# A change to a kernel

A Trainium2 kernel in raw Bass. Each change is traced through the code before it is run; then its result is given, and at the end why.

## The inputs

From the reference program:

~~~python
D_MODEL = 1024
BATCH = 1
SEQ = 256
DEPTH = 2
GDN_HEADS = 4
GDN_DK = 128
GDN_DV = 128
CONV_WIDTH = 4
GDN_CHUNK = 64
ATT_HEADS = 4
ATT_DH = 128
IDX_HEADS = 4
IDX_DH = 64
TOPK_MAX = 256
Q_BLOCK = 128
GLA_HEADS = 4
GLA_DK = D_MODEL // 2 // GLA_HEADS
GLA_DV = D_MODEL // GLA_HEADS
GLA_RANK = 16
GLA_TAU = 16.0
GLA_CHUNK = 64
N_GROUPS = 4
EXPERTS_PER_GROUP = 8
N_EXPERTS = N_GROUPS * EXPERTS_PER_GROUP
TOP_K_EXPERTS = 2
D_EXPERT = 512
MOE_BLOCK = 128
ROPE_THETA = 10000.0
EPS = 1e-6
GDN_QK = GDN_HEADS * GDN_DK
GDN_V = GDN_HEADS * GDN_DV
ATT_W = ATT_HEADS * ATT_DH
EVEN_SPLITS = [GDN_QK, GDN_QK, GDN_V, GDN_V, GDN_HEADS, GDN_HEADS,
               ATT_W, ATT_W, ATT_W, IDX_HEADS * IDX_DH, IDX_DH, IDX_HEADS]
EVEN_IN = int(sum(EVEN_SPLITS))
EVEN_MIX = GDN_V + ATT_W
ODD_SPLITS = [GLA_HEADS * GLA_DK, GLA_HEADS * GLA_DK, GLA_HEADS * GLA_DV,
              GLA_HEADS * GLA_DV, GLA_RANK]
ODD_IN = int(sum(ODD_SPLITS))
ODD_MIX = GLA_HEADS * GLA_DV
def setup_inputs(seed=0):
    out = dict(first_inputs(seed))
    for name, value in second_inputs(seed + 1).items():
        if name != "x":
            out[name + "_2"] = value
    return out
def setup_inputs(seed=0):
    import zlib
    import numpy as np
    out = dict(_drawn_inputs(seed))
    spreads = {}
    factors = {'norm_mix': 2.814,
     'gdn_dt_bias': 8.0,
     'gdn_out_norm': 6.363,
     'gla_b_gate2': 3.718,
     'gla_out_norm': 8.0,
     'router_group_b': 8.0,
     'router_exp_b': 5.638,
     'b_gate_2': 8.0,
     'b_forget_2': 64.0,
     'mla_q_norm_2': 8.0,
     'mla_kv_norm_2': 8.0,
     'conv_b_2': 5.904,
     'conv_ln_g_2': 7.117,
     'conv_ln_b_2': 8.0,
     'b_router_group_2': 8.0,
     'b_router_expert_2': 7.271}
    for name, (base, spread) in spreads.items():
        noise = np.random.default_rng([zlib.crc32(name.encode()), seed]).standard_normal(out[name].shape)
        drawn = base * np.exp(spread * noise) if base else spread * noise
        out[name] = jnp.asarray(drawn.astype(out[name].dtype))
    for name, factor in factors.items():
        out[name] = (out[name] * factor).astype(out[name].dtype)
    return out
~~~

## The kernel

This version passes the check below. Parts that the changes do not touch are left out, as marked.

~~~python
from contextlib import ExitStack
import concourse.bass as bass
import concourse.mybir as mybir
import numpy as np
ALU = mybir.AluOpType
ACT = mybir.ActivationFunctionType
F32 = mybir.dt.float32
I32 = mybir.dt.int32
U32 = mybir.dt.uint32
AX = mybir.AxisListType
P = 128
D = 1024
KD = D // P
S = 256
NT = S // P
H = 4
CH = 64
# ... lines 18 to 45 left out
    def rotation(half, heads, width, first=0):
# ... lines 47 to 59 left out
    half = np.zeros((P, 2, CH))
# ... lines 61 to 131 left out
    def skip(self, name, n=1):
        base, k = self.seen.setdefault(name, (0, 0))
        self.seen[name] = (base, k + n)
    def due(self, name, n=1):
        if self.loops:
            assert name in self.loops[-1][0] or n == 0, f"{name} in a loop"
        self.skip(name, n)
        return self.value(name)
# ... lines 140 to 172 left out
def build(nc, a, vec_at, vec_w, dense_at, out):
    ctx = ExitStack()
    with ctx:
        slab_words = NR * SLOT + vec_w + 2 * KD * S + 2 * S + 18517 + PART
        slab = ctx.enter_context(nc.sbuf_tensor("slab", [P, slab_words], F32))
        psum = ctx.enter_context(nc.psum_tensor("psum", [P, 8, 512], F32))
        sems = {n: ctx.enter_context(nc.semaphore(n)) for n in SIGNALS}
# ... lines 180 to 207 left out
        def v(name, *dims):
            at, n = vec_at[name]
            return view(VEC + at, *(dims or (n,)))
        ident, ones = v("ident"), v("ones")
        small = v("small")
        EPS6, EPS5, ONE, LQ, ZERO = (small[:, j:j + 1] for j in range(5))
        def banks(b, n, *dims):
            r = psum[:, b:b + n, :].rearrange("p a b -> p (a b)")
            m = int(np.prod(dims))
            r = r[:, 0:m]
            if len(dims) == 2:
                r = r.rearrange("p (a b) -> p a b", a=dims[0])
            if len(dims) == 3:
                r = r.rearrange("p (a b c) -> p a b c", a=dims[0], b=dims[1])
            return r
        def over(ap, *dims):
            return ap.unsqueeze(1).broadcast_to([ap.shape[0], *dims, ap.shape[-1]])
        def along(ap, n):
            return ap.unsqueeze(len(ap.shape)).broadcast_to([*ap.shape, n])
        mm = nc.tensor.matmul
        V, A = nc.vector, nc.scalar
# ... lines 229 to 280 left out
        def _(sp):
# ... lines 282 to 287 left out
            def wait_free(first, size, until, until_mod=0):
                own = range(first // 1024, (first + size) // 1024)
# ... lines 290 to 299 left out
            def fill(f, until, until_mod=0):
                first = after(at[0], SLOT)
                wait_free(first, SLOT, until, until_mod)
                src, n = f
                sp.dma_start(ring[:, first // SLOT, 0:n], src[:, 0:n]).then_inc(sems[f"slot{first // SLOT}"], 16)
# ... lines 305 to 380 left out
        PER = AO
        modc = view(PER, 48)
# ... lines 383 to 450 left out
        def pe_features(u, s, src, c0, first=None, width=512):
# ... lines 452 to 460 left out
        def pe_tokens(u, s, src, c0, n, tile, k=KD):
# ... lines 462 to 464 left out
        def act_unit(q, b, dst, func=ACT.Copy, n=512, shape=None, **kw):
            q.e.wait_ge(sems["unit_done"], q.due("unit_done"))
            src = psum[:, b % 4, 0:n]
            if shape is not None:
                src = src.rearrange("p (a b) -> p a b", a=shape)
            return A.activation(dst, src, func, **kw).then_inc(sems["lin_read"], 1)
        NSQ = view(A0 + 3200, KD, S)
        def act_squares(q, dst, wait=True):
            for b in range(KD // 2):
# ... lines 474 to 476 left out
                A.activation(dst[:, c, :], xT[:, c, :], ACT.Square, scale=D ** -0.5).then_inc(sems["sq_ready"], 1)
            act_root_table(q)
        def pe_square_sum(q, sq, bank, mean=False):
# ... lines 480 to 488 left out
        def act_root(q, dst, src):
            q.e.wait_ge(sems["moment_ready"], q.due("moment_ready"))
            A.activation(dst, src, ACT.Sqrt, bias=EPS6).then_inc(sems["root_ready"], 1)
# ... lines 492 to 494 left out
            V.reciprocal(rstd[:, 0, :], rstd[:, 0, :]).then_inc(sems["dve_step"], 1)
            q.e.wait_ge(sems["dve_step"], q.due("dve_step"))
# ... lines 497 to 500 left out
        def act_shift(q, dst, shift):
            for k in range(KD):
                q.e.wait_ge(sems["scaled_ready"], q.due("scaled_ready"))
                A.activation(dst[:, k, :], dst[:, k, :], ACT.Identity, bias=shift[:, k:k + 1]).then_inc(sems["norm_ready"], 1)
# ... lines 505 to 512 left out
        def pe_ada_columns(q, j, bank):
            q.e.wait_ge(sems["act_copied"], q.due("act_copied"))
# ... lines 515 to 520 left out
        def act_ada_rows(q, j, bank):
            q.e.wait_ge(sems["unit_done"], q.due("unit_done"))
            A.activation(ada_rows[:, j % 2, :], psum[:, bank, :], ACT.Copy).then_inc(sems["act_copied"], 1)
# ... lines 524 to 527 left out
        def pe_ada_need(q, n):
            if n > q.ada_read:
                q.e.wait_ge(sems["ada_read"], q.due("ada_read", n - q.ada_read))
                q.ada_read = n
# ... lines 532 to 539 left out
        def pe_ada_last(q):
            pe_ada_columns(q, q.ada - 1, q.ada_bank)
            q.ada_bank = None
        def pe_ada_end(q):
            pe_ada_last(q)
            pe_ada_need(q, q.ada)
        def act_ada(q, steps, b):
            for _ in range(steps):
                act_ada_rows(q, q.ada, b + q.ada % 2)
                if q.ada_bank is not None:
                    act_ada_columns(q, q.ada - 1, q.ada_bank)
                q.ada_bank = b + q.ada % 2
                q.ada += 1
        def act_ada_end(q):
            act_ada_columns(q, q.ada - 1, q.ada_bank)
            q.ada_bank = None
        def dve_ada(q, l, steps, first, last):
            q.e.wait_ge(sems["ada_read"], q.due("ada_read", steps))
            j = ADA * l + first // 4
            V.tensor_reduce(mod_raw[:, first:last], ada_parts(j, j + steps), AX.X, ALU.add).then_inc(sems["dve_step"], 1)
            q.e.wait_ge(sems["dve_step"], q.due("dve_step"))
            V.tensor_tensor(modc[:, first:last], mod_raw[:, first:last], v(f"ada_b{l}")[:, first:last], ALU.add).then_inc(sems["dve_step"], 1)
            q.e.wait_ge(sems["dve_step"], q.due("dve_step"))
# ... lines 563 to 568 left out
                V.tensor_scalar(acc, w[:, 0, :], silc[:, 0:1], None, ALU.mult).then_inc(sems["dve_step"], 1)
                for k in range(1, KD):
                    q.e.wait_ge(sems["dve_step"], q.due("dve_step"))
# ... lines 572 to 574 left out
                        ins.then_inc(sems["dve_step"], 1)
# ... lines 576 to 583 left out
        def act_mod_rows(q, bank):
            q.e.wait_ge(sems["mod_rows"], q.due("mod_rows"))
            A.activation(ada_rows, psum[:, bank:bank + 2, :], ACT.Copy).then_inc(sems["act_copied"], 1)
            q.skip("ada_columns")
        def pe_mod_columns(q, bank):
            q.e.wait_ge(sems["act_copied"], q.due("act_copied"))
            first = ident.rearrange("p (g r) -> p g r", r=32)[:, :, 0]
            for i in range(MODS // 4):
                for n in range(4):
                    ins = mm(psum[:, bank, 16 * i:16 * i + 16].rearrange("p (g n) -> p n g", n=4)[:, n, :],
                             ada_rows[:, i, P * n:P * n + P], first, start=True, stop=True, skip_group_check=True)
            ins.then_inc(sems["ada_columns"], 1)
# ... lines 596 to 602 stand in the diff
            q.e.wait_ge(sems["dve_step"], q.due("dve_step"))
        stats = view(PER + 192, NT, 4, 6)
        spread = view(PER + 240, NT, 2)
        invs, nmean = view(PER + 244, NT), view(PER + 246, NT)
        power = view(PER + 248, NT)
        ROOT2 = view(PER + 250, 1)
# ... lines 609 to 611 left out
        def gains(m):
            if m < 2:
                return coef, modc[:, 24:32]
# ... lines 615 to 619 left out
            V.tensor_tensor(w, w, along(gain, NG + E), ALU.mult).then_inc(sems["dve_step"], 1)
            q.e.wait_ge(sems["dve_step"], q.due("dve_step"))
# ... lines 622 to 626 left out
        def dve_router_weights2(q, m, bank):
            q.e.wait_ge(sems["weights_sum"], q.due("weights_sum"))
            ins = V.tensor_tensor(rbias, psum[:, bank, 0:36], v(BIAS[m]), ALU.add)
            if m >= 2:
                w = v(ROUTER[m], KD, NG + E)
                ins = V.scalar_tensor_tensor(out=w, in0=over(psum[:, bank, 36:72], KD), scalar=-1.0 / D, in1=w,
                                             op0=ALU.mult, op1=ALU.add)
            ins.then_inc(sems["weights_ready"], 1)
        def pe_turn_tokens(q, m, b, turn_banks, rbank):
# ... lines 636 to 639 left out
            for k in (2 * b, 2 * b + 1):
                for t in range(NT):
                    ins = nc.tensor.transpose(psum[:, turn_banks[b], S * t + P * (k % 2):S * t + P * (k % 2) + P],
                                              xT[:, k, P * t:P * t + P], ident)
# ... lines 644 to 661 left out
            q.e.wait_ge(sems["dve_step"], q.due("dve_step"))
            for t in range(NT):
                ins = V.bn_aggr(spread[:, t, :], stats[:, t].rearrange("p a b -> p (a b)"))
            ins.then_inc(sems["dve_step"], 1)
            q.e.wait_ge(sems["dve_step"], q.due("dve_step"))
            mean, var = spread[:, :, 0], spread[:, :, 1]
            if m < 2:
                V.tensor_tensor(power, mean, mean, ALU.mult).then_inc(sems["dve_step"], 1)
                q.e.wait_ge(sems["dve_step"], q.due("dve_step"))
# ... lines 671 to 676 left out
                ins.then_inc(sems["dve_step"], 1)
                q.e.wait_ge(sems["dve_step"], q.due("dve_step"))
# ... lines 679 to 681 left out
        def act_token_scales(q, m, turn_banks, rbank):
# ... lines 683 to 686 left out
            A.activation(raw[0:64 + NG + E, :], psum[0:64 + NG + E, rbank, 0:S], ACT.Copy).then_inc(sems["router_read"], 1)
# ... lines 688 to 697 left out
        def pe_out(q, m, src, early, late, out_banks, turn_banks, weights_at, scales=None):
# ... lines 699 to 741 left out
            dve_token_stats(q, 3, turn_banks).then_inc(sems["dve_step"], 1)
            dve_token_scales(q, m)
        class Attention:
# ... lines 745 to 749 left out
            def pe_logits(self, q, qk):
                for t in range(NT):
                    for j in (0, 2, 1, 3) if self.beside == 2 else range(H):
                        lhs, rhs = qk(j, t)
# ... lines 754 to 759 left out
                                       op0=ALU.mult, op1=op).then_inc(sems["dve_step"], 1)
                q.e.wait_ge(sems["dve_step"], q.due("dve_step"))
# ... lines 762 to 770 left out
                V.reciprocal(self.sums[:, t, :], self.sums[:, t, :]).then_inc(sems["dve_step"], 1)
                q.e.wait_ge(sems["dve_step"], q.due("dve_step"))
# ... lines 773 to 782 left out
            def act_turned(self, q):
                q.e.wait_ge(sems["turned"], q.due("turned"))
                A.activation(self.pT, banks(self.turn, 3, H, 3, P), ACT.Copy).then_inc(sems["turned_read"], 1)
            def pe_values(self, q, v_of, out_of):
                q.e.wait_ge(sems["turned_read"], q.due("turned_read"))
                for first in range(0, H, self.beside):
                    own = [list(self.order).index(h) for h in range(first, first + self.beside)]
# ... lines 790 to 803 left out
        cv = view(A0 + 3108, 12, S)
# ... lines 805 to 817 left out
        def dve_tables(q):
            inv = v("inv")
            V.tensor_copy(tab_f, tab_pos).then_inc(sems["dve_step"], 1)
            q.e.wait_ge(sems["dve_step"], q.due("dve_step"))
            for j, pos in ((0, 0), (1, 0), (2, 1)):
                V.tensor_scalar(tab_r, tab_f[:, pos, :], inv[:, j:j + 1], None, ALU.mult).then_inc(sems["dve_step"], 1)
                q.e.wait_ge(sems["dve_step"], q.due("dve_step"))
                V.tensor_scalar(tab_k, tab_r, 1.0 / TWO_PI, ROUND, ALU.mult, ALU.add).then_inc(sems["dve_step"], 1)
                q.e.wait_ge(sems["dve_step"], q.due("dve_step"))
                V.tensor_scalar(tab_k, tab_k, ROUND, None, ALU.subtract).then_inc(sems["dve_step"], 1)
                q.e.wait_ge(sems["dve_step"], q.due("dve_step"))
                V.scalar_tensor_tensor(out=tab_r, in0=tab_k, scalar=-C1, in1=tab_r, op0=ALU.mult, op1=ALU.add).then_inc(sems["dve_step"], 1)
                q.e.wait_ge(sems["dve_step"], q.due("dve_step"))
                V.scalar_tensor_tensor(out=tab_r, in0=tab_k, scalar=-C2, in1=tab_r, op0=ALU.mult, op1=ALU.add).then_inc(sems["dve_step"], 1)
                q.e.wait_ge(sems["dve_step"], q.due("dve_step"))
                V.tensor_scalar(tab_arg[:, j, 0, :], tab_r, PI, -PI, ALU.min, ALU.max)
                V.tensor_scalar(tab_r, tab_r, np.pi / 2, None, ALU.add).then_inc(sems["dve_step"], 1)
                q.e.wait_ge(sems["dve_step"], q.due("dve_step"))
                V.tensor_scalar(tab_k, tab_r, PI, -TWO_PI, ALU.is_gt, ALU.mult).then_inc(sems["dve_step"], 1)
                q.e.wait_ge(sems["dve_step"], q.due("dve_step"))
                V.tensor_tensor(tab_r, tab_r, tab_k, ALU.add).then_inc(sems["dve_step"], 1)
                q.e.wait_ge(sems["dve_step"], q.due("dve_step"))
                ins = V.tensor_scalar(tab_arg[:, j, 1, :], tab_r, PI, -PI, ALU.min, ALU.max)
                if j < 2:
                    ins.then_inc(sems["dve_step"], 1)
                    q.e.wait_ge(sems["dve_step"], q.due("dve_step"))
# ... lines 844 to 902 left out
        def act_even_in(q):
# ... lines 904 to 925 left out
            A.activation(mix[:, 4:8, :], banks(2, 2, H, S), ACT.Copy).then_inc(sems["attn_read"], 1)
# ... lines 927 to 932 left out
        def act_conv_silu(q, first, last):
            q.e.wait_ge(sems["conv_done"], q.due("conv_done"))
            A.activation(cv[:, first:last, :], cv[:, first:last, :], ACT.Silu).then_inc(sems["conv_silu"], 1)
# ... lines 936 to 948 left out
                    ins.then_inc(sems["dve_step"], 1)
                    q.e.wait_ge(sems["dve_step"], q.due("dve_step"))
# ... lines 951 to 967 left out
        def dve_rope(q, parts):
            q.e.wait_ge(sems["rot_ready"], q.due("rot_ready"))
            for i, (x, r, c, s, n) in enumerate(parts):
                V.tensor_tensor(t1[:, 0:n, :], r, over(s, n), ALU.mult)
                V.tensor_tensor(x, x, over(c, n), ALU.mult).then_inc(sems["dve_step"], 1)
                q.e.wait_ge(sems["dve_step"], q.due("dve_step"))
                ins = V.tensor_tensor(x, x, t1[:, 0:n, :], ALU.add)
                if i < len(parts) - 1:
                    ins.then_inc(sems["dve_step"], 1)
                    q.e.wait_ge(sems["dve_step"], q.due("dve_step"))
# ... lines 978 to 996 left out
                    V.tensor_scalar(score, relu[t][:, n, :], w, None, ALU.mult).then_inc(sems["dve_step"], 1)
                    q.e.wait_ge(sems["dve_step"], q.due("dve_step"))
                else:
                    V.scalar_tensor_tensor(out=score, in0=relu[t][:, n, :], scalar=w, in1=score,
                                           op0=ALU.mult, op1=ALU.add).then_inc(sems["dve_step"], 1)
                    q.e.wait_ge(sems["dve_step"], q.due("dve_step"))
# ... lines 1003 to 1005 left out
            ins.then_inc(sems["dve_step"], 1)
            q.e.wait_ge(sems["dve_step"], q.due("dve_step"))
            for n in range(TOPK // 8):
                V.max(best, work).then_inc(sems["dve_step"], 1)
                q.e.wait_ge(sems["dve_step"], q.due("dve_step"))
                V.match_replace(work, best, work, TAKEN).then_inc(sems["dve_step"], 1)
                q.e.wait_ge(sems["dve_step"], q.due("dve_step"))
            V.tensor_scalar(keep[:, t, :], work, (NEG + TAKEN) / 2, OFF, ALU.is_gt, ALU.mult).then_inc(sems["dve_step"], 1)
            q.e.wait_ge(sems["dve_step"], q.due("dve_step"))
            return V.tensor_tensor(keep[:, t, :], keep[:, t, :], causal, ALU.add)
        ADA_LATER = ADA_FIRST
        def dve_sparse(q):
# ... lines 1018 to 1027 left out
            for t in range(NT):
                sa.dve_max(q, t, over(keep[:, t, :], H))
# ... lines 1030 to 1040 left out
        TH = NT * H
        egrow = view(R0, H, S)
        decT = view(A0, TH, P)
        decN = view(A0 + 1024, TH, P)
        kd = view(R0 + 3072, 2, TH, P)
        nsq = view(W0, 2 * H, S)
        osq = view(R0 + 3072, 2 * H, S)
        kv = view(R0 + 5120, TH, 2 * P)
        Sst = [view(R0 + 7168, H, P), view(R0 + 1024, H, P)]
        vnew = view(R0 + 7680, H, P)
# ... lines 1051 to 1057 stand in the diff
        Ft, Ft2 = L4, Lt4
        beta, gl_, cN, lN, bg, dl0, dl1, g1, g2, g3, ea = (gsm[:, j, :] for j in range(11))
        def th(x, t, h):
            return x[:, t * H + h, :]
        def act_delta_norm(q):
            A.activation(nsq, cv[:, 0:8, :], ACT.Square).then_inc(sems["sq_ready"], 1)
# ... lines 1064 to 1074 left out
        def dve_gates(q):
            q.e.wait_ge(sems["lin_read"], q.due("lin_read", 3))
            V.tensor_copy(beta.rearrange("p (t h) -> p t h", t=NT), s12[:, :, 4:8])
            V.tensor_tensor(g1.rearrange("p (t h) -> p t h", t=NT), s12[:, :, 8:12], over(v("dt_bias"), NT), ALU.add).then_inc(sems["dve_step"], 1)
# ... lines 1079 to 1089 left out
        def dve_decay(q):
# ... lines 1091 to 1093 left out
            V.scalar_tensor_tensor(out=gl_.rearrange("p (t h) -> p t h", t=NT), in0=g1.rearrange("p (t h) -> p t h", t=NT),
                                   scalar=-1.0, in1=over(ea[:, 0:H], NT), op0=ALU.mult, op1=ALU.mult)\
                .then_inc(sems["gate_pre"], 1)
        def pe_decay(q):
            q.e.wait_ge(sems["gate_pre"], q.due("gate_pre", 2))
            q.e.wait_ge(sems["norms_read"], q.due("norms_read"))
            for t in range(NT):
                g = gl_[:, t * H:t * H + H]
                mm(psum[:, 6, t * H:t * H + H], v("cum64"), g, start=True, stop=True)
                mm(psum[:, 6, TH + t * H:TH + t * H + H], v("all64"), g, start=True, stop=True)
# ... lines 1104 to 1108 left out
        def dve_decay2(q):
            q.e.wait_ge(sems["cums_ready"], q.due("cums_ready"))
            V.tensor_copy(lN, psum[:, 6, TH:2 * TH])
            V.tensor_copy(cN, psum[:, 6, 0:TH]).then_inc(sems["dve_step"], 1)
# ... lines 1113 to 1119 left out
            V.tensor_tensor(lN, lN, cN, ALU.subtract).then_inc(sems["decay_pre"], 1)
        def act_decay(q):
            q.e.wait_ge(sems["decay_pre"], q.due("decay_pre"))
            A.activation(egrow, banks(4, 2, H, S), ACT.Exp)
            A.activation(decT, decT, ACT.Exp)
            A.activation(decN, decN, ACT.Exp, scale=-1.0)
            A.activation(bg, cN, ACT.Exp)
            A.activation(lN, lN, ACT.Exp).then_inc(sems["decay_ready"], 1)
        def dve_qk(q):
            q.e.wait_ge(sems["conv_silu"], q.due("conv_silu"))
            q.e.wait_ge(sems["rstd_ready"], q.due("rstd_ready"))
            V.tensor_tensor(cv[:, 0:8, :], cv[:, 0:8, :], nsq, ALU.mult).then_inc(sems["qkn_ready"], 1)
            q.e.wait_ge(sems["qkn_ready"], q.due("qkn_ready"))
        def dve_scales(q):
            q.e.wait_ge(sems["decay_ready"], q.due("decay_ready"))
            V.tensor_tensor(decT, decT, over(v("cum64"), TH), ALU.mult)
            V.tensor_tensor(decN, decN, over(v("low64"), TH), ALU.mult)
# ... lines 1137 to 1140 left out
        def pe_delta_values(q):
            q.e.wait_ge(sems["attn_read"], q.due("attn_read"))
            q.e.wait_ge(sems["conv_silu"], q.due("conv_silu", 2))
            for t in range(NT):
                for h in range(H):
                    ins = nc.tensor.transpose(psum[:, 2 + t, P * h:P * h + P], cv[:, 2 * H + h, P * t:P * t + P], ident)
            ins.then_inc(sems["values_turned"], 1)
        def dve_delta_values(q):
            q.e.wait_ge(sems["attn_read"], q.due("attn_read"))
            q.e.wait_ge(sems["values_turned"], q.due("values_turned"))
            for t in range(NT):
                for h in range(H):
                    j = t * H + h
                    ins = V.tensor_scalar(kv[:, j, P:2 * P], psum[:, 2 + t, P * h:P * h + P], beta[:, j:j + 1], None, ALU.mult)
            ins.then_inc(sems["kv_ready"], 1)
        def pe_qk(q):
            q.e.wait_ge(sems["qkn_ready"], q.due("qkn_ready"))
            for t in range(NT):
                for h in range(H):
                    k = cv[:, H + h, P * t:P * t + P]
                    mm(psum[:, t, P * h:P * h + P], k, k, start=True, stop=True)
            q.e.wait_ge(sems["decay_ready"], q.due("decay_ready"))
            for t in range(NT):
                for h in range(H):
                    c = slice(P * t, P * t + P)
                    k = cv[:, H + h, c]
                    mm(psum[:, 4 + t, P * h:P * h + P], k, cv[:, h, c], start=True, stop=True)
                    ins = nc.tensor.transpose(psum[:, 6 + t, P * h:P * h + P], k, ident)
            ins.then_inc(sems["qk_ready"], 1)
        def dve_mats(q):
            q.e.wait_ge(sems["qk_ready"], q.due("qk_ready"))
            for t in range(NT):
                for h in range(H):
                    j = t * H + h
# ... lines 1175 to 1182 stand in the diff
                for h in range(H):
                    j = t * H + h
                    ins = V.tensor_scalar(kv[:, j, 0:P], psum[:, 6 + t, P * h:P * h + P], bg[:, j:j + 1], None, ALU.mult)
            ins.then_inc(sems["kv_ready"], 1)
        def act_mats(q):
            q.e.wait_ge(sems["qk_ready"], q.due("qk_ready"))
            q.e.wait_ge(sems["scales_ready"], q.due("scales_ready"))
            for t in range(NT):
                for h in range(H):
                    j = t * H + h
                    for par, dl in enumerate((dl0, dl1)):
                        ins = A.activation(kd[:, par, j, :], psum[:, 6 + t, P * h:P * h + P], ACT.Copy, scale=dl[:, j:j + 1])
            ins.then_inc(sems["kv_read"], 1)
        def each(fn, b0):
# ... lines 1197 to 1202 stand in the diff
            pe_mod_rows(q, 0, 2)
            q.ada = q.ada_read = ADA
            q.e.wait_ge(sems["mats_ready"], q.due("mats_ready"))
            for j in range(TH):
                ins = nc.tensor.transpose(psum[:, j // H, P * (j % H):P * (j % H) + P], decN[:, j, :], ident)
# ... lines 1208 to 1287 stand in the diff
                    for h in range(H):
                        ins = mm(psum[:, 0, P * h:P * h + P], wT[:, t * H + h, :], Sst[par][:, h, :], start=True, stop=True)
                    ins.then_inc(sems["wstate_ready"], 1)
                q.e.wait_ge(sems["vnew_ready"], q.due("vnew_ready"))
                if c < NCH - 1:
# ... lines 1293 to 1301 stand in the diff
                        ins = mm(o[:, CH:P], Sst[par][:, h, :], cv[:, h, CH:P], start=False, stop=True, skip_group_check=True)
                else:
                    for h in range(H):
                        o = outs[:, h, CH * c:CH * c + CH]
                        mm(o, Sst[par][:, h, :], cv[:, h, CH * c:CH * c + CH], start=True, stop=False, skip_group_check=True)
                        ins = mm(o, vnew[:, h, :], decT[:, t * H + h, CH * par:CH * par + CH], start=False, stop=True,
                                 skip_group_check=True)
                if c > 0:
                    ins.then_inc(sems["scan_out"], 1)
                if c < NCH - 1:
                    q.e.wait_ge(sems["state_ready"], q.due("state_ready"))
            pe_ada_need(q, q.ada)
        def act_delta_ada(q):
# ... lines 1315 to 1328 stand in the diff
            V.tensor_copy(Sst[1], psum[:, 1, :].rearrange("p (a b) -> p a b", a=H)).then_inc(sems["state_ready"], 1)
            q.e.wait_ge(sems["state_ready"], q.due("state_ready"))
            for c in range(1, NCH):
                t, par = c // 2, c % 2
                r = slice(CH * par, CH * par + CH)
                q.e.wait_ge(sems["wstate_ready"], q.due("wstate_ready"))
                V.tensor_tensor(vnew[r], kv[r, t * H:t * H + H, P:2 * P],
                                psum[r, 0, :].rearrange("p (a b) -> p a b", a=H), ALU.subtract).then_inc(sems["vnew_ready"], 1)
                if c < NCH - 1:
                    q.e.wait_ge(sems["dstate_ready"], q.due("dstate_ready"))
                    for h in range(H):
                        ins = V.scalar_tensor_tensor(
                            out=Sst[1 - par][:, h, :], in0=Sst[par][:, h, :], scalar=egrow[:, h, CH * c + CH - 1:CH * c + CH],
# ... lines 1342 to 1352 left out
        def pe_head_rows(q, scales):
            q.e.wait_ge(sems["heads_scaled"], q.due("heads_scaled"))
            for h in range(H):
                ins = mm(banks(2, 2, H, S)[:, h, :], ident[:, 32 * h:32 * h + 1].broadcast_to([P, P]), scales, start=True, stop=True)
# ... lines 1357 to 1419 left out
        def pe_gla_in(q):
# ... lines 1421 to 1429 left out
            for j in range(2):
# ... lines 1431 to 1433 left out
                if j == 0:
                    q.e.wait_ge(sems["act_copied"], q.due("act_copied"))
# ... lines 1436 to 1443 left out
        def act_gla_in(q):
            q.e.wait_ge(sems["unit_done"], q.due("unit_done"))
            A.activation(glr, psum[:, 5, 0:S], ACT.Copy).then_inc(sems["act_copied"], 1)
# ... lines 1447 to 1468 left out
        def dve_gla_gates(q):
# ... lines 1470 to 1477 left out
            V.scalar_tensor_tensor(out=ek, in0=la, scalar=0.0, in1=eq, op0=ALU.min, op1=ALU.subtract).then_inc(sems["dve_step"], 1)
# ... lines 1479 to 1486 left out
            V.tensor_tensor(eq.rearrange("p h (c i) -> p (h c) i", i=CH), c, along(mid, CH), ALU.subtract).then_inc(sems["dve_step"], 1)
# ... lines 1488 to 1524 left out
        def act_gla_keys(q):
# ... lines 1526 to 1529 left out
            ins.then_inc(sems["act_copied"], 1)
        def dve_gla_att(q):
            q.e.wait_ge(sems["att_ready"], q.due("att_ready"))
            half = v("half", 2, CH)
            for t in range(NT):
                own = slice(t * H, t * H + H)
# ... lines 1536 to 1538 left out
        def pe_gla_scan(q):
            outs = banks(4, 4, 2 * H, S)
            for c in range(NCH):
# ... lines 1542 to 1549 left out
                if c == 0:
                    ins.then_inc(sems["scan_out"], 1)
                    q.e.wait_ge(sems["act_copied"], q.due("act_copied"))
# ... lines 1553 to 1754 left out
        def dve_windows(q, m):
            third, c3 = over(v("iota")[:, 0:3], TRI), counts[:, 2:]
            V.memset(sel[:, 0:2], 1.0)
            V.scalar_tensor_tensor(out=triples_of(key[:, 2:]), in0=triples_of(c3), scalar=4.0, in1=third, op0=ALU.mult, op1=ALU.subtract).then_inc(sems["dve_step"], 1)
# ... lines 1759 to 1778 left out
        def dve_window_gates(q):
            g4 = gate4.rearrange("p t (i g) -> p t i g", g=4)
            V.tensor_copy(g4[:, :, :, 1:], gates[:, :, 2:].rearrange("p t (i g) -> p t i g", g=3))
            V.tensor_tensor(spot[:, :, 2:], gates[:, :, 2:], over(sel[:, 2:], NT), ALU.mult).then_inc(sems["dve_step"], 1)
# ... lines 1783 to 1950 left out
        def act_pass(q, m, kind, pair=False, last=False):
# ... lines 1952 to 1959 left out
            A.activation(hidT[:, 0:f // P, :], banks(0, 1, f // P, P), ACT.Copy).then_inc(sems["hidT_ready"], 1)
            q.e.wait_ge(sems["unit_done"], q.due("unit_done", down))
            A.activation(ysl[:, 0:512], psum[:, 2, :], ACT.Copy).then_inc(sems["half_ready"], 1)
# ... lines 1963 to 2065 left out
        def dve_finish(q, m, kind):
# ... lines 2067 to 2087 left out
            if m < 2:
                gain, dst, done = (coef, hT, "scaled_ready") if m == 0 else (v("final"), xT, "norm_ready")
# ... lines 2090 to 2092 left out
            else:
                for b in range(4):
                    x = xT[:, 2 * b:2 * b + 2, :]
                    V.tensor_tensor(x, x, over(scale, 2), ALU.mult).then_inc(sems["dve_step"], 1)
                    q.e.wait_ge(sems["dve_step"], q.due("dve_step"))
                    V.tensor_tensor(x, x, over(centre, 2), ALU.add).then_inc(sems["scaled_ready"], 1)
# ... lines 2099 to 2119 left out
        def dve_experts(q, m, kind):
# ... lines 2121 to 2123 left out
            if m >= 2:
                q.e.wait_ge(sems["rows_read"], q.due("rows_read"))
                V.tensor_tensor(xT, xT, over(rstd[:, 0, :], KD), ALU.subtract).then_inc(sems["dve_step"], 1)
# ... lines 2127 to 2143 left out
        def pe_over(pe, m, src, fc, gates_turned, first_read, results_read):
# ... lines 2145 to 2147 left out
            with pe.If(pe.value_load(flags[0:1, m:m + 1]) > WIN):
# ... lines 2149 to 2151 left out
                mm(psum[:, 0, 0:P], v("zeros"), ident, start=True, stop=True).then_inc(over_sem(m, "used"), 1)
# ... lines 2153 to 2209 left out
        def pool_over(pool, m, fc):
            kind, l = (1, m) if fc == 4 else (2, m - 2)
            pair, triples = a[f"pairs{kind}"][l], a[f"triples{kind}"][l]
            def bring(dst, src):
                pool.dma_start(dst, src).then_inc(over_sem(m, "loaded"), 16)
            pool.wait_ge(sems["windows_ready"], m + 1)
            with pool.If(pool.value_load(flags[0:1, m:m + 1]) > WIN):
                for e in range(2):
                    for f in range(fc):
                        pool.wait_ge(over_sem(m, "used"), e * fc + (f + 1))
                        for j in range(2):
                            for s in range(4):
                                if kind == 1:
                                    src = pair[2 * j + s // 2].rearrange("p (k n) -> p k n", k=KD)
                                    first = 4 * e + 2 * (s % 2)
                                    bring(over_w13[:, j, 2 * s:2 * s + 2], src[:, first:first + 2, P * f:P * f + P])
                                else:
                                    src = pair[s // 2].rearrange("p (k n) -> p k n", k=KD)
# ... lines 2228 to 2262 left out
        def act_moe(q, m, kind, turn_banks, rbank):
# ... lines 2264 to 2266 left out
            if m >= 2:
                q.e.wait_ge(sems["rows_ready"], q.due("rows_ready"))
                A.activation(rstd, psum[:, 1, :].rearrange("p (a b) -> p a b", a=2), ACT.Copy).then_inc(sems["rows_read"], 1)
# ... lines 2270 to 2362 left out
        def act_mix2_in(q):
# ... lines 2364 to 2367 left out
            A.activation(cq, banks(2, 1, 2, S), ACT.Copy).then_inc(sems["lin_read"], 1)
# ... lines 2369 to 2463 left out
        def dve_variance(q, n, total, squares):
# ... lines 2465 to 2469 left out
            V.tensor_tensor(stat[:, 1, :], squares, lnt, ALU.subtract).then_inc(sems["var_ready"], 1)
# ... lines 2471 to 2473 left out
        def dve_centre(q, x, n):
            V.tensor_tensor(x, x, over(stat[:, 0, :], n), ALU.subtract).then_inc(sems["dve_step"], 1)
# ... lines 2476 to 2497 left out
        def dve_rotate(q):
            q.e.wait_ge(sems["rot_ready"], q.due("rot_ready"))
            for n, x in enumerate((qm, km)):
                V.tensor_tensor(mt[0:96, n], banks(4 + 2 * n, 2, H, S)[0:96], over(sinM[0:96], H), ALU.mult)
                V.tensor_tensor(x[0:96], x[0:96], over(cosM[0:96], H), ALU.mult).then_inc(sems["dve_step"], 1)
# ... lines 2503 to 2521 left out
        def act_branch(q, branch):
            q.e.wait_ge(sems["attn_ready"], q.due("attn_ready"))
            A.activation(ys[:, 2 * branch:2 * branch + 2, :], banks(0, 1, 2, S), ACT.Copy).then_inc(sems["attn_read"], 1)
# ... lines 2525 to 2560 left out
        def dve_sb(q):
            q.e.wait_ge(sems["sb_pre"], q.due("sb_pre"))
            z = banks(0, 4, H, 512)[:, :, 0:3 * P]
            V.scalar_tensor_tensor(out=sz, in0=z, scalar=CH ** -0.5, in1=over(v("strict"), H), op0=ALU.mult, op1=ALU.add).then_inc(sems["dve_step"], 1)
# ... lines 2565 to 2584 left out
        def dve_forget(q, l):
            q.e.wait_ge(sems["lin_read"], q.due("lin_read", 5))
            V.tensor_tensor(lf, lf, over(w2("b_forget_2", l), NT), ALU.add).then_inc(sems["dve_step"], 1)
            q.e.wait_ge(sems["dve_step"], q.due("dve_step"))
            V.scalar_tensor_tensor(out=lfa, in0=lf, scalar=-1.0, in1=lf, op0=ALU.mult, op1=ALU.max).then_inc(sems["act_arg"], 1)
        def dve_forget2(q):
            q.e.wait_ge(sems["act_done"], q.due("act_done"))
            V.scalar_tensor_tensor(out=lfb, in0=lf, scalar=0.0, in1=lfa, op0=ALU.min, op1=ALU.subtract).then_inc(sems["fox_gate"], 1)
# ... lines 2593 to 2867 left out
~~~

## The check

Each version is built for the chip and then run in the instruction-level simulator with its race detector on. The run must end, and the outputs must be finite and agree with the reference within bounds. A version can fail by a data race, a semaphore race, a deadlock, NaN or inf, wrong values, a read of memory that it has not written, or a refusal by the build. The simulator fills memory that was never written with NaN and refuses most reads of bytes that still belong to an earlier tile. The race detector takes semaphore waits and drains, with what follows from them, as order. Queue order serves between TensorE's matmuls and transposes, except in the row-tile case below; on another engine it does not order a compute instruction's write after an earlier compute instruction's read, whatever the distance. It also counts as data races, when nothing orders them, two engines on one PSUM bank and 32-partition quadrant, reads included; two matmuls from different row tiles of one tiling mode into one bank and quadrant; and two Pool instructions in which different Q7 cores both read or both write the same 16 partitions, the cores being counted from each operand's start partition. A wait on an engine's compute instruction covers its earlier compute instructions. Most reads of SBUF or PSUM bytes last written under another tensor's name are refused, padding included.

## Change 1, to the kernel above

~~~diff
--- before.py
+++ after.py
@@ -596,7 +596,7 @@
         def dve_mod(q, l, bank):
             q.skip("ada_columns", ADA_FIRST)
             q.e.wait_ge(sems["ada_columns"], q.due("ada_columns"))
-            V.tensor_tensor(modc[:, 16:48], psum[:, bank, 0:32], v(f"ada_b{l}")[:, 16:48], ALU.add)
+            return V.tensor_tensor(modc[:, 16:48], psum[:, bank, 0:32], v(f"ada_b{l}")[:, 16:48], ALU.add)
         def dve_coef(q, half, gain):
             V.scalar_tensor_tensor(out=coef, in0=modc[:, 24 * half + 8:24 * half + 16], scalar=1.0, in1=gain,
                                    op0=ALU.add, op1=ALU.mult).then_inc(sems["dve_step"], 1)
@@ -1051,7 +1051,7 @@
         Pt = view(HO, TH, P)
         Lt = view(HO + 1024, TH, P)
         Em = view(A0 + 2048, TH, P)
-        wT = Em
+        wT = blkN = Em
         L2, Lt2 = view(R0 + 1024, TH, P), view(R0 + 2048, TH, P)
         L4, Lt4 = decN, Lt
         L8, Fm = L2, Lt2
@@ -1175,8 +1175,9 @@
                     ins = V.scalar_tensor_tensor(out=th(decN, t, h), in0=psum[:, t, P * h:P * h + P], scalar=beta[:, j:j + 1],
                                                  in1=th(decN, t, h), op0=ALU.mult, op1=ALU.mult)
             ins.then_inc(sems["mats_ready"], 1)
+            q.e.wait_ge(sems["mats_ready"], q.due("mats_ready"))
+            V.tensor_tensor(blkN, decN, over(v("blk16"), TH), ALU.mult)
             V.tensor_tensor(decT, banks(4, 2, TH, P), decT, ALU.mult)
-            V.tensor_tensor(cv[:, 0:H, :], cv[:, 0:H, :], egrow, ALU.mult)
         def dve_keys(q):
             q.e.wait_ge(sems["kv_read"], q.due("kv_read"))
             for t in range(NT):
@@ -1197,6 +1198,11 @@
             for j in range(TH):
                 lhs, rhs = fn(j)
                 ins = mm(psum[:, b0 + j // H, P * (j % H):P * (j % H) + P], lhs, rhs, start=True, stop=True)
+            return ins
+        HALVES = (range(0, H), range(H, TH))
+        def pe_wide(lhs, own):
+            for j in own:
+                ins = mm(psum[:, 4 + j // 2, 256 * (j % 2):256 * (j % 2) + 256], lhs[:, j, :], kv[:, j, :], start=True, stop=True)
             return ins
         def pe_inverse(q):
             q.e.wait_ge(sems["kv_ready"], q.due("kv_ready"))
@@ -1208,80 +1214,84 @@
             ins.then_inc(sems["tri_ready"], 1)
             pe_mod_columns(q, 2)
             q.e.wait_ge(sems["tri_read"], q.due("tri_read"))
-            each(lambda j: (Lt[:, j, :], decN[:, j, :]), 0)
-            each(lambda j: (decN[:, j, :], Lt[:, j, :]), 2).then_inc(sems["tri_ready"], 1)
+            each(lambda j: (Lt[:, j, :], blkN[:, j, :]), 0)
+            q.e.wait_ge(sems["tri_read"], q.due("tri_read"))
+            each(lambda j: (blkN[:, j, :], Lt[:, j, :]), 2).then_inc(sems["tri_ready"], 1)
+            q.e.wait_ge(sems["tri_read"], q.due("tri_read"))
+            q.e.wait_ge(sems["act_copied"], q.due("act_copied"))
+            each(lambda j: (Lt2[:, j, :], L2[:, j, :]), 0)
+            each(lambda j: (L2[:, j, :], Lt2[:, j, :]), 2)
+            each(lambda j: (L2[:, j, :], Pt[:, j, :]), 4).then_inc(sems["tri_ready"], 1)
             q.e.wait_ge(sems["kv_ready"], q.due("kv_ready"))
             pe_ada(q, 1, 6)
             q.e.wait_ge(sems["tri_read"], q.due("tri_read"))
-            each(lambda j: (Lt2[:, j, :], L2[:, j, :]), 0)
-            each(lambda j: (L2[:, j, :], Lt2[:, j, :]), 2)
-            each(lambda j: (L2[:, j, :], Pt[:, j, :]), 4).then_inc(sems["tri_ready"], 1)
+            q.e.wait_ge(sems["act_copied"], q.due("act_copied"))
+            each(lambda j: (Lt4[:, j, :], L4[:, j, :]), 0)
+            q.e.wait_ge(sems["tri_read"], q.due("tri_read"))
+            each(lambda j: (L4[:, j, :], Pt[:, j, :]), 4).then_inc(sems["tri_ready"], 1)
             pe_ada(q, 1, 6)
             q.e.wait_ge(sems["tri_read"], q.due("tri_read"))
-            each(lambda j: (Lt4[:, j, :], L4[:, j, :]), 0)
-            each(lambda j: (L4[:, j, :], Pt[:, j, :]), 4).then_inc(sems["tri_ready"], 1)
+            q.e.wait_ge(sems["act_copied"], q.due("act_copied"))
+            each(lambda j: (L8[:, j, :], Pt[:, j, :]), 4).then_inc(sems["tri_ready"], 1)
             pe_ada_last(q)
-            q.e.wait_ge(sems["tri_read"], q.due("tri_read"))
-            each(lambda j: (L8[:, j, :], Pt[:, j, :]), 4).then_inc(sems["tri_ready"], 1)
-            pe_ada_need(q, q.ada)
             q.e.wait_ge(sems["tri_read"], q.due("tri_read"))
             each(lambda j: (Em[:, j, :], Pt[:, j, :]), 0)
             each(lambda j: (Pt[:, j, :], Em[:, j, :]), 2)
-            for j in range(TH):
-                ins = mm(psum[:, 4 + j // 2, 256 * (j % 2):256 * (j % 2) + 256], Pt[:, j, :], kv[:, j, :], start=True, stop=True)
-            ins.then_inc(sems["tri_ready"], 1)
-            q.e.wait_ge(sems["tri_read"], q.due("tri_read", 2))
+            pe_ada_need(q, q.ada)
+            pe_wide(Pt, range(TH)).then_inc(sems["tri_ready"], 1)
+            q.e.wait_ge(sems["tri_read"], q.due("tri_read"))
             each(lambda j: (Fm[:, j, :], Ft[:, j, :]), 0)
-            for j in range(TH):
-                ins = mm(psum[:, 4 + j // 2, 256 * (j % 2):256 * (j % 2) + 256], Ft[:, j, :], kv[:, j, :], start=True, stop=True)
-            ins.then_inc(sems["tri_ready"], 1)
+            q.e.wait_ge(sems["act_copied"], q.due("act_copied"))
+            for half in HALVES:
+                pe_wide(Ft, half).then_inc(sems["tri_ready"], 1)
             pe_ada(q, 1, 2)
-            q.e.wait_ge(sems["tri_read"], q.due("tri_read"))
-            for j in range(TH):
-                ins = mm(psum[:, 4 + j // 2, 256 * (j % 2):256 * (j % 2) + 256], Ft2[:, j, :], kv[:, j, :], start=True, stop=True)
-            ins.then_inc(sems["tri_ready"], 1)
+            q.e.wait_ge(sems["act_copied"], q.due("act_copied"))
+            for half in HALVES:
+                q.e.wait_ge(sems["tri_read"], q.due("tri_read"))
+                pe_wide(Ft2, half).then_inc(sems["tri_ready"], 1)
             pe_ada(q, 1, 2)
-            q.e.wait_ge(sems["tri_read"], q.due("tri_read"))
-            for j in range(TH):
-                ins = nc.tensor.transpose(psum[:, j // H, P * (j % H):P * (j % H) + P], kv[:, j, 0:P], ident)
-            ins.then_inc(sems["tri_ready"], 1)
-            q.e.wait_ge(sems["tri_read"], q.due("tri_read"))
+            for half in HALVES:
+                q.e.wait_ge(sems["tri_read"], q.due("tri_read"))
+                for j in half:
+                    ins = nc.tensor.transpose(psum[:, j // H, P * (j % H):P * (j % H) + P], kv[:, j, 0:P], ident)
+                ins.then_inc(sems["tri_ready"], 1)
         def dve_inverse(q):
             b02, b22, b42 = (banks(b, 2, TH, P) for b in (0, 2, 4))
             wide = banks(4, 4, TH, 2 * P)
             q.e.wait_ge(sems["tri_ready"], q.due("tri_ready"))
-            blk, off = over(v("blk16"), TH), over(v("off16"), TH)
-            V.tensor_tensor(Em, decN, off, ALU.mult)
-            V.tensor_tensor(Lt, b02, blk, ALU.mult).then_inc(sems["dve_step"], 1)
-            q.e.wait_ge(sems["dve_step"], q.due("dve_step"))
-            dve_mod(q, 0, 2)
-            V.tensor_tensor(decN, decN, blk, ALU.mult)
-            V.tensor_tensor(Pt, over(ident, TH), Lt, ALU.subtract).then_inc(sems["tri_read"], 1)
+            V.tensor_tensor(Lt, b02, over(v("blk16"), TH), ALU.mult).then_inc(sems["tri_read"], 1)
+            dve_mod(q, 0, 2).then_inc(sems["tri_read"], 1)
+            q.e.wait_ge(sems["tri_read"], q.due("tri_read"))
+            V.tensor_tensor(Pt, over(ident, TH), Lt, ALU.subtract)
+            q.e.wait_ge(sems["tri_ready"], q.due("tri_ready"))
+            V.tensor_copy(Lt2, b22).then_inc(sems["tri_read"], 1)
+            V.tensor_tensor(Em, decN, over(v("off16"), TH), ALU.mult)
             dve_keys(q)
+            q.e.wait_ge(sems["kv_ready"], q.due("kv_ready", 2))
             q.e.wait_ge(sems["tri_ready"], q.due("tri_ready"))
-            V.tensor_copy(L2, b02)
-            V.tensor_copy(Lt2, b22).then_inc(sems["tri_read"], 1)
-            q.e.wait_ge(sems["tri_ready"], q.due("tri_ready"))
-            V.tensor_copy(L4, b02)
-            V.tensor_copy(Lt4, b22)
-            V.tensor_tensor(Pt, b42, Pt, ALU.add).then_inc(sems["tri_read"], 1)
-            q.e.wait_ge(sems["tri_ready"], q.due("tri_ready"))
-            V.tensor_copy(L8, b02)
+            V.tensor_copy(L4, b02).then_inc(sems["tri_read"], 1)
             V.tensor_tensor(Pt, b42, Pt, ALU.add).then_inc(sems["tri_read"], 1)
             q.e.wait_ge(sems["tri_ready"], q.due("tri_ready"))
             V.tensor_tensor(Pt, b42, Pt, ALU.add).then_inc(sems["tri_read"], 1)
             q.e.wait_ge(sems["tri_ready"], q.due("tri_ready"))
+            V.tensor_tensor(Pt, b42, Pt, ALU.add).then_inc(sems["tri_read"], 1)
+            V.tensor_tensor(cv[:, 0:H, :], cv[:, 0:H, :], egrow, ALU.mult)
+            V.memset(vnew[CH:P], 0.0)
+            q.e.wait_ge(sems["tri_ready"], q.due("tri_ready"))
             V.tensor_copy(Ft, b02)
             V.tensor_copy(Fm, b22).then_inc(sems["tri_read"], 1)
-            q.e.wait_ge(sems["tri_ready"], q.due("tri_ready"))
-            V.tensor_copy(Ft2, b02)
-            V.tensor_tensor(kv, kv, wide, ALU.subtract).then_inc(sems["tri_read"], 1)
-            q.e.wait_ge(sems["tri_ready"], q.due("tri_ready"))
-            V.tensor_tensor(kv, kv, wide, ALU.add).then_inc(sems["tri_read"], 1)
-            q.e.wait_ge(sems["tri_ready"], q.due("tri_ready"))
-            V.tensor_copy(wT, b02).then_inc(sems["tri_read"], 1)
+            q.skip("tri_read", 7)
+            for op in (ALU.subtract, ALU.add):
+                for n, half in enumerate(HALVES):
+                    q.e.wait_ge(sems["tri_ready"], q.due("tri_ready"))
+                    own = kv[:, half[0]:half[-1] + 1, :]
+                    V.tensor_tensor(own, own, wide[:, half[0]:half[-1] + 1, :], op).then_inc(sems["tri_read"], 1)
+            q.skip("tri_ready", 2)
+            q.e.wait_ge(sems["tri_read"], q.due("tri_read", 4))
         def pe_delta_scan(q):
             outs = banks(4, 2, H, S)
+            pe_ada_last(q)
+            q.e.wait_ge(sems["act_copied"], q.due("act_copied", 2))
             for c in range(NCH):
                 t, par = c // 2, c % 2
                 if c > 0:
@@ -1293,9 +1303,7 @@
                     for h in range(H):
                         ins = mm(psum[:, 1, P * h:P * h + P], kd[:, par, t * H + h, :], vnew[:, h, :], start=True, stop=True)
                     ins.then_inc(sems["dstate_ready"], 1)
-                if c == 0:
-                    pe_ada_last(q)
-                elif c == 1:
+                if c == 1:
                     for h in range(H):
                         o = outs[:, h, :]
                         mm(o[:, 0:P], vnew[:, h, :], decT[:, h, :], start=True, stop=False, skip_group_check=True)
@@ -1315,14 +1323,23 @@
             act_mod_rows(q, 2)
             q.ada = ADA
             act_mats(q)
-            act_ada(q, 2, 6)
+            b02, b22 = banks(0, 2, TH, P), banks(2, 2, TH, P)
+            def copy(dst, src, n):
+                q.e.wait_ge(sems["tri_ready"], q.due("tri_ready", n))
+                A.activation(dst, src, ACT.Copy).then_inc(sems["act_copied"], 1)
+            copy(L2, b02, 2)
+            copy(Lt4, b22, 1)
+            act_ada(q, 1, 6)
+            copy(L8, b02, 1)
+            act_ada(q, 1, 6)
             act_ada_end(q)
-            q.e.wait_ge(sems["tri_ready"], q.due("tri_ready", 6))
-            A.activation(kv, banks(4, 4, TH, 2 * P), ACT.Copy).then_inc(sems["tri_read"], 1)
+            copy(kv, banks(4, 4, TH, 2 * P), 2)
+            copy(Ft2, b02, 1)
             act_ada(q, 2, 2)
+            copy(wT[:, 0:H, :], b02[:, 0:H, :], 4)
+            copy(wT[:, H:TH, :], b02[:, H:TH, :], 1)
             act_ada_end(q)
         def dve_delta_scan(q):
-            V.memset(vnew[CH:P], 0.0)
             V.tensor_copy(vnew[0:CH], kv[0:CH, 0:H, P:2 * P]).then_inc(sems["vnew_ready"], 1)
             q.e.wait_ge(sems["vnew_ready"], q.due("vnew_ready"))
             q.e.wait_ge(sems["dstate_ready"], q.due("dstate_ready"))
~~~

### Trace

1. Hunks in order.
 - `dve_mod` now returns its instruction (bank 2 into `modc`).
 - `blkN` aliases `Em` (A0+2048..3072), like `wT`.
 - `dve_mats` waits `mats_ready`, writes `blkN`, and loses the `cv`*`egrow` multiply.
 - `HALVES` and `pe_wide` are added (banks 4..7).
 - `pe_inverse` and `dve_inverse` are reordered on `tri_ready`, `tri_read`, `act_copied`.
 - The scan opens with `pe_ada_last` and an `act_copied` wait of 2.
 - `act_delta_ada` now has seven `copy` calls; the `vnew` memset moves earlier.

2. `dve_mats`: the last `decN` product carries `mats_ready`, and the Vector engine waits on it before `V.tensor_tensor(blkN, decN, ...)`. That wait is needed, because the Trainium skill's VectorE page says a same-engine read after write is not made safe by the DRAIN. Source and wait agree. Other engines' older uses of A0+2048 are in lines left out.

3. `tri_ready` on TensorE, in order:
 - 1: transposes, banks 0-1.
 - 2: `Lt`/`blkN` products, banks 0-3.
 - 3: banks 0-5.
 - 4: `L4` products.
 - 5: `L8`,`Pt`.
 - 6: `Em` products plus wide `Pt`.
 - 7, 8: wide `Ft` halves.
 - 9, 10: wide `Ft2` halves.
 - 11, 12: `kv` transposes.

 `tri_read` on VectorE: 1 `Lt`, 2 `dve_mod`, 3 `Lt2`, 4 `L4`, 5, 6 and 7 `Pt` adds, 8 `Fm`, 9 and 10 subtract halves, 11 and 12 add halves. TensorE waits: 1; 2; 3; 4; 5; 6; 7; 8; 9, 10; 11, 12. Twelve against twelve. ScalarE no longer increments `tri_read`, so each wait has one source.

4. `act_copied` on ScalarE: 1 mod rows, 2 `L2`, 3 `Lt4`, 4 ada rows A, 5 `L8`, 6 ada rows B, 7 `kv`, 8 `Ft2`, 9 rows C, 10 rows D, 11 and 12 `wT` halves. TensorE: `pe_mod_columns` takes 1 and the explicit wait takes 2. The body of `pe_ada` is left out; `act_ada` shows the pairing of rows j with columns j-1, which is assumed to be mirrored. Then the first call waits on none and the explicit wait is 3. The second call's columns A take 4, `L8` is 5, and `pe_ada_last` (B) takes 6. `kv` is 7 and `Ft2` is 8. The call for D takes 9, `pe_ada_last` in the scan takes 10, and `due(..., 2)` gives 12. Each value lands on the intended copy.

5. ScalarE's `tri_ready` waits: `copy(L2, b02, 2)` 2, `Lt4` 3, `L8` 4, `kv` 6, `Ft2` 7, `wT` 11 and 12. The value 7 comes after `each(Fm, Ft)` into banks 0-1 and half 0, so `Ft2` reads finished data. VectorE waits 1, 2, 3, 4, 5, 6, then 7, 8, 9, 10, then skips 2 to 12. For its own `tri_read`, the first wait is 1, the skip of 7 gives 8, and `due(4)` gives 12, the last increment.

6. First rounds on VectorE. `Lt` carries 1 and `dve_mod` 2; the wait for 1 covers `Lt` before `Pt` reads it. Is bank 2 overwritten while `dve_mod` reads it? TensorE waits for 2 before `each(lambda j: (blkN..., Lt...), 2)`. The first product, into banks 0-1, needs 1 only, and 1 also covers the earlier `blkN` write. `Em` overwrites `blkN` after `tri_ready` 2, when both products have ended.

7. Does `L4` (the bytes of `decN`) get written over the read by `V.tensor_tensor(Em, decN, ...)` with only queue order between? Between them stand `dve_keys`, whose last instruction raises `kv_ready`, and the wait `due("kv_ready", 2)`: one increment from `dve_delta_values`, one from `dve_keys`. That wait covers the earlier `Em` instruction. The suspected race is not there.

8. ScalarE's new writes. `L2` after `tri_ready` 2: R0+1024..2048 is clear of `egrow`, `kd` and `kv`. `Lt4` is the bytes of `Lt`: VectorE's read for `Pt` precedes `tri_read` 3, which TensorE awaits before `tri_ready` 3, and ScalarE awaits 3. `L8` over `L2`: readers ended with `tri_ready` 3, and ScalarE awaits 4. `Ft2` over `Lt4`: its reader ended by 4, and the wait is 7. `wT` over `Em`: readers ended at 6, the wait is 11.
 `kv`: written after 6, when wide `Pt` has read it; the `Ft` products and then the subtract follow `act_copied` 7. VectorE gets this through `tri_ready` 7.

9. Banks. The Trainium skill's PSUM page makes any two engines on one bank and quadrant a collision, reads included.
 - After 2: ScalarE reads 0-1, VectorE 2-3.
 - After 3: VectorE reads 0-1 and 4-5, ScalarE 2-3. TensorE rewrites 0-1 after `tri_read` 4 and `act_copied` 3, and 4-5 after `tri_read` 5.
 - After 4: ScalarE reads 0-1, VectorE 4-5; the rewrite of 4-5 needs `tri_read` 6, of 0-1 needs `act_copied` 5.
 - Ada rows in 6-7: `kv_ready` 2 ends VectorE's `dve_keys` reads, and `kv_read` before it ends ScalarE's. `pe_ada_need` stands before `pe_wide(Pt, ...)` covers 6-7.
 - After 6: VectorE 0-3, ScalarE 4-7. `each(Fm, Ft)` into 0 needs `tri_read` 8; `pe_wide(Ft, ...)` needs `act_copied` 7.
 - After 7: ScalarE 0-1, VectorE 4-5 then 6-7. Rows C and D use 2-3, last read before `tri_read` 8.
 - `Ft2` half 0 writes 4-5 after 9 while VectorE reads 6-7; half 1 waits 10.
 - Transposes into bank 0 follow `act_copied` 8. Bank 0 is then read by ScalarE while TensorE writes bank 1: different banks.

10. Halves: `range(0, 4)` gives `4 + j // 2` = 4, 4, 5, 5 and `kv[:, 0:4, :]`; `range(4, 8)` gives banks 6-7 and `kv[:, 4:8, :]`. `wide` of TH by 256 maps j to bank 4 + j//2. The subtract of F·kv comes before the add of F²·kv, as the old formula has it; the intermediate `Ft2` comes from `(Fm, Ft)` as before. The add rewrites `kv` only after `tri_ready` 9 or 10, which follow the matmul reads.

11. Moved items. `cv` times `egrow`: the old unscaled readers in `pe_qk` ended by `qk_ready`, and the scan's matmuls read it after `tri_read` 8 and later. `vnew[CH:P]` at R0+7680 lies beyond `kv` (ends R0+7168) and `Sst[0]` (ends R0+7680); `vnew_ready` comes later on VectorE, after the final own wait, so TensorE sees the zeros. Whether a ring fill still uses that slot rests on lines left out.

12. Deadlock. TensorE's wait for 3 needs `Lt2`, issued before `dve_keys`; ScalarE's `act_mats` waits on nothing of the inverse. ScalarE's `L8` needs `tri_ready` 4, which of ScalarE's copies needs only ones already issued. `wT` copies need 11 and 12, raised before the scan's `pe_ada_last`; `act_ada_end` then needs columns D, raised on row copy 10. No cycle.

13. Scan start: bank 1 is written after `act_copied` 12, so the `wT` read has ended, and banks 4-5 after `tri_read` 12. `kd` was written before those copies on ScalarE. `pe_ada_need(q, q.ada)` still closes the scan. A wait on `act_copied` by another engine would need the extra increments skipped; every printed one is on TensorE.

14. No fault found in the printed lines. The riskiest new access is `V.tensor_copy(L4, b02)` over `decN`, closed by `due("kv_ready", 2)`; next is ScalarE's `Lt4` over `Lt`, closed by `tri_read` 3 ahead of `tri_ready` 3. Residual risk lies in earlier tenants of `Em` and `vnew` and in unseen `act_copied` waits. The forecast is a pass.

Verdict before the run: it passes the check (chance of passing: 85 in 100).

### Result

The version passed the check.

## Why change 1 passed

A near version failed with a data race:

~~~text
PsumBankConflict: PSUM bank conflict (core 0): Activation READ(psum) and the earlier PE WRITE(psum) both use PSUM bank 1, partitions 0-31, and nothing orders them: the earlier instruction is PE instruction #594 and engine Activation is only synchronized with PE instructions through #590.
Prior Instruction I-1639 :  PE Matmult out=[dt.float32@psum_set+896:[[4096, 128], [1, 128]]] in=[dt.float32@slab_set+52807:[[56280, 128], [1, 128]], dt.float32@slab_set+48199:[[56280, 128], [1, 128]]] start_tensor_calc=True stop_tensor_calc=True tile_size=(128, 128) tile_position=(0, 0)  update:S[dstate_ready]++1
[cut]
~~~

From that version to this one:

~~~diff
--- before.py
+++ after.py
@@ -1291,8 +1291,8 @@
         def pe_delta_scan(q):
             outs = banks(4, 2, H, S)
+            pe_ada_last(q)
+            q.e.wait_ge(sems["act_copied"], q.due("act_copied", 2))
             for c in range(NCH):
                 t, par = c // 2, c % 2
-                if c == 1:
-                    q.e.wait_ge(sems["act_copied"], q.due("act_copied", 2))
                 if c > 0:
                     for h in range(H):
@@ -1304,7 +1304,5 @@
                         ins = mm(psum[:, 1, P * h:P * h + P], kd[:, par, t * H + h, :], vnew[:, h, :], start=True, stop=True)
                     ins.then_inc(sems["dstate_ready"], 1)
-                if c == 0:
-                    pe_ada_last(q)
-                elif c == 1:
+                if c == 1:
                     for h in range(H):
                         o = outs[:, h, :]
~~~

The place most easily broken is the handover of bank 1 from the inverse to the scan. ScalarE reads it in `copy(wT[:, H:TH, :], b02[:, H:TH, :], 1)`, while at `c == 0` TensorE writes the same bank with `kd` times `vnew`. This version waits with `q.due("act_copied", 2)` before the loop. `pe_ada_last` takes 10, so the wait is for 12, the second `wT` half.

The near version put that wait under `if c == 1:`, so the trip `c == 0` wrote bank 1 with no wait for the copy. Its message names a matmul with `update:S[dstate_ready]++1` at psum offset 896. That is 512 + 3·128, bank 1 with `h` = 3. Activation was synchronized through #590 and the matmul is #594, which fits four `dstate` matmuls after the last transpose. The Activation instruction is not printed; it is likely the second `wT` copy.

The deciding rule is that two engines on one PSUM bank and quadrant need order, reads included. The check, the message and the Trainium skill's PSUM page all state it. `pe_ada_last` moved ahead of the wait, which keeps the counts in order, 10 then 12. The other handovers hold mainly by the `tri_ready`, `tri_read` and `act_copied` counts, twelve each on the assumed ada pairing, by `kv_ready` for the `L4` copy over `decN`, and by `kv_ready` and `pe_ada_need` for banks 6-7.

The trace in hindsight. The forecast was right. Step 13 decided it: bank 1 is written after `act_copied` 12, so the `wT` read has ended. That is the line whose later placement failed in the near version. The recount gives twelve `tri_ready`, twelve `tri_read` and twelve `act_copied`, and the addresses of step 11 agree. Step 14 ranked the `L4` copy as riskiest and did not single out the bank 1 handover, though step 13 had closed it. Step 4 rested on the left-out body of `pe_ada`, and steps 2, 11 and 13 left open earlier tenants of `Em` and `vnew` and unseen `act_copied` waits. The pass settles these doubts for the simulator only; a chip is not run.

To carry over. When PSUM evacuation moves to another engine, find the next matmul that writes each evacuated bank, in the following phase too. Check that the wait for the last copy stands before its first loop trip.
